# A change to a kernel

A Trainium2 kernel in Tile. Each change is traced through the code before it is run; then its result is given, and at the end why.

## The inputs

From the reference program:

~~~python
D_MODEL = 1024
BATCH = 1
SEQ = 1024
DEPTH = 1
CTX_LEN = 256
GRID_W = 64
EPS = 1e-6
N_MOD = 6
A_WIDTH = D_MODEL
A_GROUPS = 8
A_GROUP_DIM = A_WIDTH // A_GROUPS
A_CHUNK = 128
B_HEADS = 4
B_DK = D_MODEL // 2 // B_HEADS
B_DV = D_MODEL // B_HEADS
B_QK_WIDTH = B_HEADS * B_DK
B_V_WIDTH = B_HEADS * B_DV
GATE_RANK = 16
GATE_TEMP = 16.0
GLA_CHUNK = 64
D_FF = ((8 * D_MODEL // 3 + 255) // 256) * 256
IN_SIZES = (A_WIDTH, A_WIDTH, B_QK_WIDTH, B_QK_WIDTH, B_V_WIDTH, B_V_WIDTH,
            GATE_RANK, GATE_RANK, D_MODEL, D_MODEL)
kernel_name = "hybrid_gmlp_gla_diffusion_block"
_first_inputs = setup_inputs
_narrow_inputs = setup_inputs
~~~

The reference program's inputs, by name, type and shape:

~~~text
x: float32 [1, 1024, 1024]
c: float32 [1, 1024]
ctx: float32 [1, 256, 1024]
c_ctx: float32 [1024]
w_ada: float32 [1, 1024, 6144]
b_ada: float32 [1, 6144]
norm1_g: float32 [1, 1024]
w_in: float32 [1, 1024, 7200]
ln_v_g: float32 [1, 1024]
ln_v_b: float32 [1, 1024]
w_spatial: float32 [1, 8, 128, 128]
b_spatial: float32 [1, 8, 128]
w_alpha_f: float32 [1, 16, 512]
b_alpha_f: float32 [1, 512]
w_alpha_b: float32 [1, 16, 512]
b_alpha_b: float32 [1, 512]
gla_norm_g: float32 [1, 1024]
w_branch_a: float32 [1, 1024, 1024]
w_branch_b: float32 [1, 1024, 1024]
w_out: float32 [1, 1024, 1024]
norm2_g: float32 [1, 1024]
w_ffn_in: float32 [1, 1024, 5632]
w_ffn_out: float32 [1, 2816, 1024]
final_norm_g: float32 [1024]
~~~

## The kernel

This version passes the check below. Parts that the changes do not touch are left out, as marked.

~~~python
from contextlib import ExitStack
import concourse.bass as bass
import concourse.tile as tile
from concourse import mybir
from concourse.masks import make_identity
from concourse._compat import with_exitstack
F32 = mybir.dt.float32
F32R = mybir.dt.float32r
U32 = mybir.dt.uint32
AF = mybir.ActivationFunctionType
ALU = mybir.AluOpType
AX = mybir.AxisListType
PSUM = bass.MemoryType.PSUM
P = 128
T = 1024
TC = 256
D = 1024
KT = D // P
NT = T // P
NTC = TC // P
HEADS = 4
DV = 256
EPS = 1e-6
C_U, C_V, C_Q, C_K, C_VV, C_R, C_AF, C_GA, C_GB = 0, 1024, 2048, 2560, 3072, 4096, 5120, 5152, 6176
DFF = 2816
NF = DFF // P
@with_exitstack
def block_kernel(
    ctx: ExitStack,
    tc: tile.TileContext,
    x,
    c,
    ctx_in,
    c_ctx,
    w_ada,
    b_ada,
    norm1_g,
# ... lines 38 to 52 left out
    w_ffn_out,
    final_norm_g,
    out,
):
# ... lines 57 to 61 left out
    cst = ctx.enter_context(tc.tile_pool(name="cst", bufs=1))
    slots = ctx.enter_context(tc.tile_pool(name="slots", bufs=40))
    wraw = ctx.enter_context(tc.tile_pool(name="wraw", bufs=3))
    wspl = ctx.enter_context(tc.tile_pool(name="wspl", bufs=4))
    scope = ctx.enter_context(ExitStack())
    small = scope.enter_context(tc.tile_pool(name="small", bufs=2))
    dram = ctx.enter_context(tc.tile_pool(name="dram", bufs=1, space=bass.MemoryType.DRAM))
    psm = ctx.enter_context(tc.tile_pool(name="psm", bufs=4, space=PSUM))
    psg = ctx.enter_context(tc.tile_pool(name="psg", bufs=4, space=PSUM))
    uid = [0]
    def nm(s):
        uid[0] += 1
        return f"{s}_{uid[0]}"
    def slot(shape, dt=F32):
        return slots.tile(shape, dt, tag="s", name=nm("s"))
    def bank(shape=(P, 512)):
        return psm.tile(list(shape), F32, tag="m", name=nm("m"))
    def gbank(shape=(P, 512)):
        return psg.tile(list(shape), F32, tag="g", name=nm("g"))
    def f(ap):
        return ap.bitcast(F32)
    ident = cst.tile([P, P], F32, name="ident")
    make_identity(nc, ident)
    prow_c = cst.tile([16, P], F32, name="prow_c")
    nc.sync.dma_start(prow_c[0:8, :], c[0].rearrange("(k p) -> k p", p=P))
    nc.sync.dma_start(prow_c[8:16, :], c_ctx.rearrange("(k p) -> k p", p=P))
    prow = cst.tile([48, P], F32, name="prow")
# ... lines 89 to 94 left out
    for n2 in range(2):
        nc.gpsimd.dma_start(brow[n2], b_ada[0:1, n2 * 1024:(n2 + 1) * 1024])
    sel = cst.tile([1, 4], F32, name="sel")
    nc.vector.memset(sel[:, 0:2], 1.0)
    nc.vector.memset(sel[:, 2:4], 0.0)
    ones = cst.tile([P, P], F32, name="ones")
    nc.vector.memset(ones, 1.0)
    nhalf = cst.tile([P, 8], F32, name="nhalf")
    nc.vector.memset(nhalf, -0.5)
    mtmp = slot([P, 2, P])
    mask_up = cst.tile([P, P], U32, name="mask_up")
    mask_lo = cst.tile([P, P], U32, name="mask_lo")
    nc.gpsimd.affine_select(out=mtmp[:, 0, :], in_=ones, pattern=[[1, P]], compare_op=ALU.is_ge, fill=0.0, base=0, channel_multiplier=-1)
    nc.gpsimd.affine_select(out=mtmp[:, 1, :], in_=ones, pattern=[[-1, P]], compare_op=ALU.is_ge, fill=0.0, base=0, channel_multiplier=1)
    nc.vector.tensor_copy(mask_up, mtmp[:, 0, :])
    nc.vector.tensor_copy(mask_lo, mtmp[:, 1, :])
    gab = slot([P, KT, 32])
    nc.gpsimd.dma_start(gab, w_in[:, C_AF:C_AF + 32].rearrange("(k p) f -> p k f", p=P))
    wg = slot([P, 512])
    nc.gpsimd.memset(wg, 0.0)
    for d, wa in enumerate((w_alpha_f[0], w_alpha_b[0])):
        for q in range(3):
            nc.gpsimd.dma_start(wg[64 * d + 16 * q:64 * d + 16 * q + 16, :], wa)
    wsc = slot([P, 2, 512], F32R)
    wgt, scanm = wsc[:, 0, :], wsc[:, 1, :]
    sm = slot([P, 512])
    nc.gpsimd.memset(sm, 1.0)
    nc.gpsimd.memset(sm.rearrange("p (c t) -> p c t", t=64)[:, :, 0:1], 0.0)
    nc.gpsimd.tensor_copy(scanm, sm)
    attzt = slot([P, 2, 512])
    nc.gpsimd.memset(attzt, 0.0)
    attz = [attzt[:, i, :] for i in range(2)]
    ptp = gbank()
    nc.tensor.transpose(ptp[:, :16], prow_c, ident[:16, :16])
    cs = cst.tile([P, KT, 2], F32, name="cs")
# ... lines 130 to 133 left out
    cs4 = cst.tile([P, KT, 4], F32R, name="cs4")
    nc.vector.tensor_copy(cs4[:, :, 0:2], cs)
    nc.vector.tensor_sub(cs4[:, :, 2:4], cs, f(cs4[:, :, 0:2]))
    pcol = cst.tile([P, 48], F32, name="pcol")
    n1c, n2c, lngc, lnbc, glac = (pcol[:, 8 * i:8 * i + 8] for i in range(5))
    bac = (pcol[:, 40:44], pcol[:, 44:48])
    def rstd_of(ss, n, width):
        r = small.tile([P, 8], F32, tag="rstd", name=nm("rstd"), bufs=6)
        nc.vector.tensor_scalar(r[:, :n], ss, 1.0 / width, EPS, op0=ALU.mult, op1=ALU.add)
        nc.gpsimd.tensor_tensor(r[:, :n], r[:, :n], nhalf[:, :n], op=ALU.pow)
        return r
    def rms_scaled(xt, dst=None):
        if dst is None:
            dst = slot([P, D])
        ss = small.tile([P, 1], F32, tag="ss", name=nm("ss"), bufs=4)
        nc.scalar.activation(dst, xt, AF.Square, accum_out=ss)
        r = rstd_of(ss, 1, D)
        nc.vector.tensor_scalar(dst, xt, r[:, 0:1], None, op0=ALU.mult)
        return dst
    def modulate_T(xn_tiles, ks, dst, scale, shift, flip):
        n = P * len(xn_tiles)
        pt = gbank()
        for i, k in enumerate(ks):
            for j, xt in enumerate(xn_tiles):
                nc.tensor.transpose(pt[:, i * n + j * P:i * n + (j + 1) * P], xt[:, k * P:(k + 1) * P], ident)
        for i, k in enumerate(ks):
            src, hi_ap, lo_ap = pt[:, i * n:(i + 1) * n], dst(0, k), dst(1, k)
            raw = small.tile([P, 512], F32, tag="raw", name=nm("raw"), bufs=4)
            nc.scalar.activation(hi_ap, src, AF.Identity, bias=shift(k), scale=scale(k))
            nc.vector.tensor_scalar(raw[:, :n], src, scale(k), shift(k), op0=ALU.mult, op1=ALU.add)
            (nc.gpsimd if flip(k) else nc.vector).tensor_sub(lo_ap, raw[:, :n], f(hi_ap))
    class Fm:
        def __init__(self, halves=2):
            self.t = [[[] for _ in range(KT // 2)] for _ in range(2)]
            for _ in range(halves):
                self.more()
        def more(self):
            for part in range(2):
                for k in range(KT // 2):
                    self.t[part][k].append(slot([P, 2, 512], F32R))
        def get(self, part, k, t0, n):
            h, o = divmod(t0, 512)
            return self.t[part][k // 2][h][:, k % 2, o:o + n]
    def normed(xs, fm_get, scale, shift):
        for t0 in range(0, len(xs), 4):
            grp = xs[t0:t0 + 4]
            w = P * len(grp)
            each = 512 // w
            for k in range(0, KT, each):
                modulate_T(grp, range(k, k + each), lambda part, k: fm_get(part, k, t0 * P, w), scale, shift, lambda k: k % 2 == 1)
    hc = [[slot([P, 4, TC], F32R) for _ in range(2)] for _ in range(2)]
    def hc_get(part, k, t0, n):
        return hc[part][k // 4][:, k % 4, t0:t0 + n]
    lo_sub = [None]
    def split_w(raw, shape, pool=None):
        if pool is None:
            hi = wspl.tile(shape, F32R, tag="w", name=nm("whi"))
            lo = wspl.tile(shape, F32R, tag="w", name=nm("wlo"))
        else:
            hi, lo = slot(shape, F32R), slot(shape, F32R)
        nc.scalar.copy(hi, raw)
        lo_sub[0] = nc.vector.tensor_sub(lo, raw, f(hi)).ins
        return hi, lo
    def raw_w(shape):
        return wraw.tile(shape, F32, tag="r", name=nm("wr"))
    first = [None]
    def load_in_order(dst, src):
        if first[0] is None:
            first[0] = nc.sync.dma_start(dst, src).ins
        else:
            with tc.issue_after(first[0]):
                first[0] = nc.sync.dma_start(dst, src).ins
    nload = [0]
    def load_w(dst, src):
        nload[0] += 1
        if nload[0] <= 3:
            load_in_order(dst, src)
        else:
            with tc.issue_after(first[0]):
                nc.sync.dma_start(dst, src)
    def load_fm(w, c0):
        raw = raw_w([P, KT, P])
        load_w(raw, w[:, c0:c0 + P].rearrange("(k p) f -> p k f", p=P))
        return split_w(raw, [P, KT, P])
    PASS = ((0, 0), (0, 1), (1, 0))
    def mm_fm(ps, ws, get, t0, n, nk=KT):
        for k in range(nk):
            for i, (a, b) in enumerate(PASS):
                nc.tensor.matmul(ps, ws[a][:, k, :], get(b, k, t0, n), start=k == 0 and i == 0, stop=k == nk - 1 and i == 2)
    def tm_unit(w, c0, get, nt, evac):
        banks = [bank((P, 2, 256)) for _ in range(nt // 2)]
        for kh in range(2):
            raw = raw_w([P, 4, 256])
            load_w(raw, w[kh * 512:(kh + 1) * 512, c0:c0 + 256].rearrange("(k p) f -> p k f", p=P))
            ws = split_w(raw, [P, 4, 256])
            for tp, ps in enumerate(banks):
                for j in range(2):
                    for k in range(4):
                        for i, (a, b) in enumerate(PASS):
                            nc.tensor.matmul(
                                ps[:, j, :], get(b, 4 * kh + k, (2 * tp + j) * P, P), ws[a][:, k, :],
                                start=kh == 0 and j == 0 and k == 0 and i == 0, stop=kh == 1 and k == 3 and i == 2, skip_group_check=True,
                            )
                if kh == 1:
                    evac(ps, tp)
    def fm_unit(w, c0, get, evac, halves=(0, 1)):
        ws = load_fm(w, c0)
        for h in halves:
            ps = bank()
            mm_fm(ps, ws, get, h * 512, 512)
            evac(ps, h)
        return ws
    def rows_of(src, n):
        tiles = []
        for t in range(n):
            xt = slot([P, D])
            load_in_order(xt, src[t * P:(t + 1) * P, :])
            tiles.append(xt)
        return tiles
    pada = [bank((4, 512)) for _ in range(4)]
    for n2 in range(2):
        for h in range(2):
            nc.tensor.matmul(pada[2 * n2 + h], sel, brow[n2][:, h * 512:(h + 1) * 512], start=True, stop=False)
    graw = raw_w([P, KT, P])
    nc.vector.memset(graw, 0.0)
    for k in range(KT):
        for n2 in range(2):
            w = slot([P, 1024])
            load_in_order(w, w_ada[k * P:(k + 1) * P, n2 * 1024:(n2 + 1) * 1024])
            ws = split_w(w, [P, 1024], pool=True)
            for h in range(2):
                for a in range(2):
# ... lines 266 to 278 left out
    def aft_evac(dst, ps):
        nc.scalar.copy(dst, ps)
        for d in range(2):
            sl = slice(64 * d + 32, 64 * d + 64)
            nc.vector.tensor_sub(dst[sl], ps[sl], f(dst[sl]))
# ... lines 284 to 293 left out
    sh1 = cst.tile([P, 8, 2], F32, name="sh1")
    s1 = cst.tile([P, 8, 2], F32, name="s1")
# ... lines 296 to 302 left out
    msk = small.tile([P, 2, 2], F32, tag="msk", name="msk", bufs=1)
# ... lines 304 to 313 left out
    ps = bank()
# ... lines 315 to 321 left out
        ps = bank()
        mm_fm(ps[:, :TC], ws, hc_get, 0, TC)
        nc.scalar.copy(kc[:, h, :], ps[:, :TC])
        def evac(ps, tp, h=h):
            if h == 0:
                xl.extend(rows_of(x, NT))
                xl[:4] = [rms_scaled(t) for t in xl[:4]]
            for j in range(2):
                nc.scalar.copy(vc[j][:, h, :], ps[:, j, :])
# ... lines 331 to 336 left out
    def log_gates(d, pieces):
# ... lines 338 to 352 left out
        lt = small.tile([P, T // 64], F32, tag="lt", name=nm("lt"), bufs=4)
        nc.vector.tensor_copy(lt, e.rearrange("p (c t) -> p c t", t=64)[:, :, 63 if d == 0 else 0])
        return e, gt, lt
    def gates(d, pieces):
        e, gt, lt = log_gates(d, pieces)
        e4 = e.rearrange("p (s c t) -> p s c t", c=2, t=64)[:, :, d, :]
        l2 = lt.rearrange("p (s c) -> p s c", c=2)[:, :, d]
        nc.vector.tensor_sub(e4, e4, l2.unsqueeze(2).to_broadcast([P, NT, 64]))
        nc.scalar.activation(gt, e, AF.Exp, scale=1.0 / 16)
        nc.scalar.activation(e, e, AF.Exp, scale=-1.0 / 16)
        return lt, gt, e
    def kv_products(kmat, sls, vs):
        ptr = gbank()
        kt = small.tile([P, 2, P], F32, tag="kt", name=nm("kt"), bufs=2)
        for j, sl in enumerate(sls):
            nc.tensor.transpose(ptr[:, j * P:(j + 1) * P], kmat[:, sl], ident)
        nc.scalar.copy(kt[:, :len(sls), :], ptr[:, :P * len(sls)])
        pkv = gbank((P, 2, DV))
        for j, vt in enumerate(vs):
            nc.tensor.matmul(pkv[:, j, :], kt[:, j, :], vt, start=j == 0, stop=True, skip_group_check=True)
        return pkv
    def seq(n):
        return slice(n * P, (n + 1) * P)
    aft = slot([P, T], F32R)
    for h in range(2):
        ps = bank()
# ... lines 379 to 381 left out
    def gate_b(h):
        for fo in (2 * h, 2 * h + 1):
            def evac(ps, hf, fo=fo):
                sl = slice(hf * 512, (hf + 1) * 512)
                sr = small.tile([P, 512], F32, tag="raw", name=nm("sr"), bufs=4)
                nc.scalar.activation(sr, ps, AF.Silu)
                nc.vector.tensor_mul(braw[fo][:, sl], braw[fo][:, sl], sr)
            fm_unit(w_in, C_R + fo * P, hT.get, evac)
    def head_gates(h):
        eqs, eks, dec = [], [], []
        for d in range(2):
            lt, eq, ek = gates(d, [(h, aft[:, o:o + 512], o) for o in (0, 512)])
            eqs.append(eq)
            eks.append(ek)
            dc = small.tile([P, NT], F32, tag="dec", name=nm("dec"), bufs=4)
            nc.vector.tensor_add(dc[:, :NT - 1], lt[:, 1:2 * NT - 2:2], lt[:, 2:2 * NT:2])
            nc.vector.tensor_copy(dc[:, NT - 1:NT], lt[:, 0:1] if d == 0 else lt[:, 2 * NT - 1:2 * NT])
            nc.scalar.activation(dc, dc, AF.Exp, scale=1.0 / 16)
            dec.append(dc)
        return eqs, eks, dec
    def head_products(h, eqs, eks):
        def times(es, scale):
            def evac(ps, hf):
                for e in es:
                    sl = e[:, hf * 512:(hf + 1) * 512]
                    nc.vector.scalar_tensor_tensor(sl, ps, scale, sl, op0=ALU.mult, op1=ALU.mult)
            return evac
        v = [slot([P, 4, DV]) for _ in range(2)]
        tm_unit(w_in, C_VV + h * DV, hT.get, NT, lambda ps, tp: nc.scalar.copy(v[tp // 2][:, 2 * (tp % 2):2 * (tp % 2) + 2, :], ps))
        fm_unit(w_in, C_K + h * P, hT.get, times(eks, 1.0))
        fm_unit(w_in, C_Q + h * P, hT.get, times(eqs, float(P) ** -0.5))
        return v
    def head(h, qq, kk, dec, v, between):
        def vt(n):
            return v[n // 4][:, n % 4, :]
        last = [None]
        def in_order(emit):
            if last[0] is None:
                last[0] = emit().ins
            else:
                with tc.issue_after(last[0]):
                    last[0] = emit().ins
        store = [[slot([P, 4, DV]) for _ in range(2)] for _ in range(2)]
        def mst(d, n):
            return store[d][n // 4][:, n % 4, :]
# ... lines 427 to 432 left out
        def keys_T(d, ns):
            ptr = gbank()
            kt = small.tile([P, 2, P], F32, tag="kt", name=nm("kt"), bufs=2)
            def emit():
                for j, n in enumerate(ns):
                    r = nc.tensor.transpose(ptr[:, j * P:(j + 1) * P], kk[d][:, seq(n)], ident)
                return r
            in_order(emit)
            nc.scalar.copy(kt[:, :len(ns), :], ptr[:, :P * len(ns)])
            return kt
        def advance(d, ns, kt):
            pkv = gbank((P, 2, DV))
            def emit():
                for j, n in enumerate(ns):
                    r = nc.tensor.matmul(pkv[:, j, :], kt[:, j, :], vt(n), start=j == 0, stop=True, skip_group_check=True)
                return r
            in_order(emit)
            for j, n in enumerate(ns):
                n2 = n + 1 - 2 * d
                t = small.tile([P, DV], F32, tag="nst", name=nm("nst"), bufs=3)
                nc.vector.tensor_add(t, pkv[:, j, :], mst(d, n))
                nc.vector.tensor_scalar(mst(d, n2), t, dec[d][:, min(n, n2):min(n, n2) + 1], None, op0=ALU.mult)
        kts = []
        for i in range(len(groups) + 1):
            if i < len(groups):
                kts.append(keys_T(*groups[i]))
            if i >= 1:
                advance(*groups[i - 1], kts[i - 1])
        between()
        rb = [slot([P, T]) for _ in range(2)]
        def scores(hf):
            for d, mask in ((0, mask_up), (1, mask_lo)):
                pa = gbank((P, 4, P))
                def emit():
                    for j in range(4):
                        sl = seq(4 * hf + j)
                        r = nc.tensor.matmul(pa[:, j, :], kk[d][:, sl], qq[d][:, sl], start=j == 0, stop=True, skip_group_check=True)
                    return r
                in_order(emit)
                nc.vector.copy_predicated(
                    out=attz[d].rearrange("p (s i) -> p s i", i=P), mask=mask.unsqueeze(1).to_broadcast([P, 4, P]), data=pa
                )
            att = small.tile([P, 4, P], F32, tag="raw", name=nm("att"), bufs=4)
            nc.vector.tensor_add(att.rearrange("p s i -> p (s i)"), attz[0], attz[1])
            return att
        def outputs(jp, att):
            po = gbank((P, 2, DV))
            def emit():
                for j in range(2):
                    n = 2 * jp + j
                    nc.tensor.matmul(po[:, j, :], qq[1][:, seq(n)], mst(1, n), start=j == 0, stop=False, skip_group_check=True)
                    nc.tensor.matmul(po[:, j, :], qq[0][:, seq(n)], mst(0, n), start=False, stop=False, skip_group_check=True)
                for j in range(2):
                    n = 2 * jp + j
                    r = nc.tensor.matmul(po[:, j, :], att[:, n % 4, :], vt(n), start=False, stop=True, skip_group_check=True)
                return r
            in_order(emit)
            on = small.tile([P, 2, DV], F32, tag="raw", name=nm("on"), bufs=4)
            ss = small.tile([P, 2], F32, tag="ss2", name=nm("ss2"))
# ... lines 492 to 497 left out
        def outputs_T(jp, on):
            pt = gbank((P, 2, DV))
            def emit():
                for fo in range(2):
                    for j in range(2):
                        r = nc.tensor.transpose(pt[:, fo, j * P:(j + 1) * P], on[:, j, fo * P:(fo + 1) * P], ident)
                return r
            in_order(emit)
            for fo in range(2):
                nc.vector.tensor_scalar(rb[fo][:, 2 * jp * P:2 * (jp + 1) * P], pt[:, fo, :], glac[:, 2 * h + fo:2 * h + fo + 1], None, op0=ALU.mult)
        atts = [scores(0), scores(1)]
        ons = []
        for jp in range(5):
            if jp < 4:
                ons.append(outputs(jp, atts[jp // 2]))
            if jp >= 1:
                outputs_T(jp - 1, ons[jp - 1])
# ... lines 515 to 517 left out
    for d in range(2):
        ek, _, lt = log_gates(d, [(h, aftc, h * TC) for h in range(HEADS)])
        left = small.tile([P, 2 * NT], F32, tag="left", name=nm("left"), bufs=1)
# ... lines 521 to 523 left out
        ek3 = ek.rearrange("p (c t) -> p c t", t=64)
        nc.vector.tensor_sub(ek3, left.unsqueeze(2).to_broadcast([P, 2 * NT, 64]), ek3)
        nc.scalar.activation(ek, ek, AF.Exp, scale=1.0 / 16)
        nc.vector.tensor_mul(ek, ek, kc.rearrange("p h t -> p (h t)"))
        dc = small.tile([P, HEADS], F32, tag="dcc", name=nm("dcc"))
        nc.scalar.activation(dc, t2[:, :, d].rearrange("p (h n) -> p h n", n=NTC)[:, :, 1 - d], AF.Exp, scale=1.0 / 16)
        order = (0, 1) if d == 0 else (1, 0)
        for h in range(HEADS):
            pkv = kv_products(ek, [seq(2 * h + n) for n in order], [vc[n][:, h, :] for n in order])
            m = small.tile([P, DV], F32, tag="nst", name=nm("nst"), bufs=3)
# ... lines 534 to 536 left out
    for h in range(HEADS):
        now, ahead = ahead, None
        def between():
            global_next.append(head_gates(h + 1) if h + 1 < HEADS else None)
        global_next = []
        head(h, *now, v, between)
        ahead = global_next[0]
        if ahead:
            v = head_products(h + 1, *ahead[:2])
    def split_act(raw):
        hi, lo = slot([P, T], F32R), slot([P, T], F32R)
        nc.scalar.copy(hi, raw)
        nc.vector.tensor_sub(lo, raw, f(hi))
        return hi, lo
    bs = []
# ... lines 552 to 554 left out
    def act_get(lst):
        return lambda part, k, t0, n: lst[k][part][:, t0:t0 + n]
    def ada_cols(chunk, dst):
        acc = slot([P, D])
        nc.vector.memset(acc, 0.0)
        nc.gpsimd.dma_start(acc[0:1, :], b_ada[0:1, chunk * D:(chunk + 1) * D])
        for k in range(KT):
            w = raw_w([P, D])
# ... lines 563 to 565 left out
        for hf in range(2):
            pb = gbank((P, 4, P))
            nc.tensor.matmul(pb, ones, acc[:, hf * 512:(hf + 1) * 512], start=True, stop=True)
            t = small.tile([P, 4, P], F32, tag="raw", name=nm("adat"), bufs=4)
            nc.vector.tensor_mul(t, pb, ident.unsqueeze(1).to_broadcast([P, 4, P]))
            nc.vector.tensor_reduce(dst[:, 4 * hf:4 * hf + 4], t, axis=AX.X, op=ALU.add)
    def row_of(col):
        row = slot([P, D])
        for hf in range(2):
            pb = gbank((P, 4, P))
            for j in range(4):
                k = 4 * hf + j
                nc.tensor.matmul(pb[:, j, :], col[:, k:k + 1].to_broadcast([P, P]), ident, start=j == 0, stop=True, skip_group_check=True)
            nc.vector.tensor_copy(row[:, hf * 512:(hf + 1) * 512], pb.rearrange("p j i -> p (j i)"))
        return row
    mods = [cst.tile([P, 8], F32, name=f"mod{i}") for i in range(4)]
    ada = (step for i in range(4) for step in ada_cols(2 + i, mods[i]))
    y = []
    for fo in range(KT):
        sg = slot([P, T])
        fm_unit(w_in, C_GB + fo * P, hT.get, lambda ps, hf: nc.scalar.activation(sg[:, hf * 512:(hf + 1) * 512], ps, AF.Sigmoid))
        [next(ada, None) for _ in range(3 if fo else 0)]
        def evac(ps, hf):
            sl = slice(hf * 512, (hf + 1) * 512)
            nc.vector.tensor_mul(sg[:, sl], ps, sg[:, sl])
        fm_unit(w_branch_b, fo * P, act_get(bs), evac)
        [next(ada, None) for _ in range(2)]
        y.append(sg)
    next(ada, None)
    g1, sh2, s2, g2 = mods
    nc.vector.tensor_scalar(s2, s2, 1.0, None, op0=ALU.add)
    nc.vector.tensor_mul(s2, s2, n2c)
# ... lines 598 to 600 left out
    for hf in range(2):
        pt = gbank((P, 4, P))
        for j in range(4):
            nc.tensor.transpose(pt[:, j, :], wsp[:, 4 * hf + j, :], ident)
        nc.scalar.copy(wspT[:, 4 * hf:4 * hf + 4, :], pt)
    bsp = slot([P, 8, P])
    nc.gpsimd.dma_start(bsp.rearrange("p g q -> p (g q)"), b_spatial[0].rearrange("g q -> (g q)").partition_broadcast(P))
    for hf in range(2):
        pb = gbank((P, 4, P))
        nc.tensor.matmul(pb, ones, wspT[:, 4 * hf:4 * hf + 4, :], start=True, stop=True)
        for j in range(4):
            g = 4 * hf + j
            nc.vector.scalar_tensor_tensor(bsp[:, g, :], pb[:, j, :], lnbc[:, g:g + 1], bsp[:, g, :], op0=ALU.mult, op1=ALU.add)
    KH = NF // 2
    lh, rh = slice(0, 512), slice(512, 1024)
    wsum = [{n: dram.tile([P, 512], F32, name=f"ws{n}{k}", tag=f"ws{n}{k}") for n in ("T1", "T2", "T3", "T4")} for k in range(KH)]
    def weight_sums():
        for k in range(KH):
            top, low = slot([P, D]), slot([P, D])
            nc.sync.dma_start(top, w_ffn_out[k * P:(k + 1) * P, :])
            nc.sync.dma_start(low, w_ffn_out[(k + KH) * P:(k + KH + 1) * P, :])
            b11, b12, b21, b22 = top[:, lh], top[:, rh], low[:, lh], low[:, rh]
            nc.vector.tensor_sub(b12, b22, b12)
            nc.vector.tensor_add(b11, b12, b11)
# ... lines 625 to 631 left out
    stats = small.tile([P, NT, 4, 6], F32, tag="bst", name="bst", bufs=1)
    for gp in range(4):
        def evac(ps, tp):
            t = vg[gp][tp // 2][:, 2 * (tp % 2):2 * (tp % 2) + 2, :]
            nc.scalar.activation(t, ps, AF.Gelu)
            for j in range(2):
                nc.vector.bn_stats(stats[:, 2 * tp + j, gp, :], t[:, j, :])
        [next(wsums, None) for _ in range(3)]
        tm_unit(w_in, C_V + gp * 256, hT.get, NT, evac)
    mv = small.tile([P, NT, 2], F32, tag="mv", name="mv", bufs=1)
    for tt in range(NT):
        nc.vector.bn_aggr(mv[:, tt, :], stats[:, tt])
    r = rstd_of(mv[:, :, 1], NT, 1.0)
    shift = small.tile([P, NT], F32, tag="shift", name="shift", bufs=1)
    nc.vector.scalar_tensor_tensor(shift, mv[:, :, 0], -1.0, r, op0=ALU.mult, op1=ALU.mult)
    for gp in range(4):
        for tt in range(NT):
            t = vg[gp][tt // 4][:, tt % 4, :]
            if tt % 2:
                nc.scalar.activation(t, t, AF.Identity, bias=shift[:, tt:tt + 1], scale=r[:, tt:tt + 1])
            else:
                nc.vector.tensor_scalar(t, t, mv[:, tt, 0:1], r[:, tt:tt + 1], op0=ALU.subtract, op1=ALU.mult)
    as_ = [None] * KT
    late = {}
    for g in range(8):
        halves = []
        def evac(ps, hf):
            u = small.tile([P, 512], F32, tag="raw", name=nm("u"), bufs=4)
            nc.scalar.activation(u, ps, AF.Gelu)
            halves.append(u)
        fm_unit(w_in, C_U + g * P, hT.get, evac)
        if g < 4:
            as_[g] = slot([P, T], F32R), slot([P, T], F32R)
        elif g < 7:
            late[g] = slot([P, T])
        for hf in range(2):
            pm = gbank((P, 4, P))
            for j in range(4):
                nc.tensor.matmul(
                    pm[:, j, :], vg[g // 2][hf][:, j, (g % 2) * P:(g % 2) * P + P], wspT[:, g, :], start=j == 0, stop=True, skip_group_check=True
                )
            mx = small.tile([P, 4, P], F32, tag="raw", name=nm("mx"), bufs=4)
            nc.vector.scalar_tensor_tensor(mx, pm, lngc[:, g:g + 1], bsp[:, g, :].unsqueeze(1).to_broadcast([P, 4, P]), op0=ALU.mult, op1=ALU.add)
            mx = mx.rearrange("p s i -> p (s i)")
            sl = slice(hf * 512, (hf + 1) * 512)
            a = late[g][:, sl] if g in late else mx
            nc.vector.tensor_mul(a, halves[hf], mx)
            halves[hf] = a
        if g == 7:
            for i, u in late.items():
                as_[i] = split_act(u)
            as_[g] = slot([P, T], F32R), slot([P, T], F32R)
        if g not in late:
            for hf, a in enumerate(halves):
                hi, lo = (t[:, hf * 512:(hf + 1) * 512] for t in as_[g])
                nc.scalar.copy(hi, a)
                nc.vector.tensor_sub(lo, a, f(hi))
    def gate_a(fo):
        sg = []
        def evac(ps, hf):
            sg.append(small.tile([P, 512], F32, tag="raw", name=nm("sg"), bufs=4))
            nc.scalar.activation(sg[hf], ps, AF.Sigmoid)
        fm_unit(w_in, C_GA + fo * P, hT.get, evac)
        return sg
    def out_weights(n):
        cols = slice(n * 512, (n + 1) * 512)
        parts = []
        for kp in range(KT // 2):
            raw = raw_w([P, 2, 512])
            nc.sync.dma_start(raw, w_out[kp * 256:(kp + 1) * 256, cols].rearrange("(k p) f -> p k f", p=P))
            (nc.vector if kp % 2 else nc.gpsimd).tensor_mul(raw, raw, g1r[:, cols].unsqueeze(1).to_broadcast([P, 2, 512]))
            parts.append(split_w(raw, [P, 2, 512], pool=True))
        return parts
    nxt = gate_a(0)
    for fo in range(KT):
        sg, nxt = nxt, gate_a(fo + 1) if fo + 1 < KT else None
        if fo + 2 == KT:
            g1r = row_of(g1)
        def evac(ps, hf):
            sl = slice(hf * 512, (hf + 1) * 512)
            nc.vector.tensor_mul(sg[hf], ps, sg[hf])
            nc.vector.tensor_add(y[fo][:, sl], y[fo][:, sl], sg[hf])
        fm_unit(w_branch_a, fo * P, act_get(as_), evac)
        if fo + 2 == KT:
            wo = out_weights(0)
    yF = Fm()
    for hf in range(2):
        for k in range(KT):
            hi, lo = (yF.get(part, k, hf * 512, 512) for part in range(2))
            nc.scalar.copy(hi, y[k][:, hf * 512:(hf + 1) * 512])
            nc.vector.tensor_sub(lo, y[k][:, hf * 512:(hf + 1) * 512], f(hi))
    def pe(ins):
        return tc.keep_in_program_order(ins)
    x2d = [dram.tile([P, D], F32, name=f"x2d{tt}", tag=f"x2d{tt}") for tt in range(NT)]
    x2, xns = [], []
    def project(n, tt, wo):
        cols = slice(n * 512, (n + 1) * 512)
        if n == 0:
            xt = slot([P, D])
            nc.sync.dma_start(xt, x[tt * P:(tt + 1) * P, :])
            x2.append(xt)
        xt = x2[tt]
        ps = bank()
        for k in range(KT):
            for i, (a, b) in enumerate(PASS):
                pe(nc.tensor.matmul(ps, yF.get(b, k, tt * P, P), wo[k // 2][a][:, k % 2, :], start=k == 0 and i == 0, stop=k == KT - 1 and i == 2))
        nc.vector.tensor_add(xt[:, cols], xt[:, cols], ps)
        if n == 1:
            xn = slot([P, D])
            rms_scaled(xt, xn)
            xns.append(xn)
            nc.sync.dma_start(x2d[tt], xt)
    blk = [[None, None], [None, None]]
    def block_T(t, get_bank):
        for j in range(2):
            blk[j][t] = [slot([P, 2, 512]) for _ in range(2)]
        for k in range(KT):
            pt = get_bank()
            for i in range(4):
                pe(nc.tensor.transpose(pt[:, i * P:(i + 1) * P], xns[4 * t + i][:, k * P:(k + 1) * P], ident))
            dst = blk[k // 4][t][(k % 4) // 2][:, k % 2, :]
            if k % 2:
                nc.vector.tensor_scalar(dst, pt, s2[:, k:k + 1], sh2[:, k:k + 1], op0=ALU.mult, op1=ALU.add)
            else:
                nc.scalar.activation(dst, pt, AF.Identity, bias=sh2[:, k:k + 1], scale=s2[:, k:k + 1])
    def parts_of(raw, shape=(P, 2, 512)):
        hi, lo = slot(list(shape), F32R), slot(list(shape), F32R)
        nc.scalar.copy(hi, raw)
        nc.vector.tensor_sub(lo, raw, f(hi))
        return hi, lo
    def combined(op, xs, ys, eng):
        out = []
        for i, (a, b) in enumerate(zip(xs, ys)):
            o = slot([P, 2, 512])
            getattr(eng[i], op)(o, a, b)
            out.append(o)
        return out
    def moving(tiles):
        return [parts_of(t) for t in tiles]
    for tt in range(NT):
        project(0, tt, wo)
    wo = out_weights(1)
    for tt in range(6):
        project(1, tt, wo)
    block_T(0, gbank)
    op_t = {}
    op_t["B11"], op_t["B21"] = moving(blk[0][0]), moving(blk[1][0])
# ... lines 779 to 781 left out
    small = ctx.enter_context(tc.tile_pool(name="small2", bufs=2, reuse_waits="tile"))
    def weights(fi, which=(0, 1)):
        got = []
        for i in which:
            w = raw_w([P, KT, P])
            nc.sync.dma_start(w, w_ffn_in[:, i * DFF + fi * P:i * DFF + (fi + 1) * P].rearrange("(k p) f -> p k f", p=P))
            got.append(w)
        return got
    def weights_a(va):
        hi, lo = split_w(va, [P, KT, P])
        return {"A11": (hi[:, 0:4, :], lo[:, 0:4, :]), "A12": (hi[:, 4:8, :], lo[:, 4:8, :])}
    def weights_s(va, ga, ops, eng):
        a11, a12, a21, a22 = va[:, 0:4, :], va[:, 4:8, :], ga[:, 0:4, :], ga[:, 4:8, :]
        s32, s14 = slot([P, 2, 4, P]), slot([P, 2, 4, P])
        nc.vector.tensor_sub(s32[:, 0], a11, a21)
        nc.vector.tensor_sub(s32[:, 1], a22, s32[:, 0])
        eng.tensor_add(s14[:, 0], s32[:, 1], a11)
        eng.tensor_sub(s14[:, 1], a12, s32[:, 1])
        hi, lo = parts_of(s32, (P, 2, 4, P))
        ops["S3"], ops["S2"] = ((hi[:, i], lo[:, i]) for i in range(2))
        hi, lo = parts_of(s14, (P, 2, 4, P))
        ops["S1"], ops["S4"] = ((hi[:, i], lo[:, i]) for i in range(2))
        both = slot([P, 2, 4, P], F32R)
        nc.scalar.copy(both[:, 0], a22)
        nc.vector.tensor_sub(both[:, 1], a22, f(both[:, 0]))
        ops["A22"] = both[:, 0], both[:, 1]
    def product(ps, wts, mov, start):
        for k in range(4):
            for i, (a, b) in enumerate(PASS):
                pe(nc.tensor.matmul(ps, wts[a][:, k, :], mov[k // 2][b][:, k % 2, :], start=start and k == 0 and i == 0, stop=k == 3 and i == 2, skip_group_check=True))
    actd = [dram.tile([P, T], F32, name=f"actd{fi}", tag=f"actd{fi}") for fi in range(NF)]
    def tmp(s):
        return small.tile([P, 512], F32, tag="ev", name=nm(s), bufs=6)
    def first(q):
        q["A"] = gbank()
        product(q["A"], q["ops"]["A11"], op_t["B11"], True)
        q["p1"] = tmp("p1")
        nc.scalar.copy(q["p1"], q["A"])
    def second(q):
        product(q["A"], q["ops"]["A12"], op_t["B21"], False)
    def rest(q, fi, mid=None):
        ops, p1 = q["ops"], q["p1"]
        X, Y, q7, u3 = bank(), bank(), tmp("q7"), tmp("u3")
        product(X, ops["S3"], op_t["T3"], True)
        nc.scalar.copy(q7, X)
        if mid:
            mid()
        product(X, ops["S2"], op_t["T2"], False)
        nc.vector.tensor_add(u3, X, p1)
        nc.gpsimd.tensor_sub(q7, u3, q7)
        product(Y, ops["S1"], op_t["T1"], True)
        nc.vector.tensor_add(u3, Y, u3)
        nc.scalar.activation(u3, u3, AF.Silu)
        product(X, ops["A22"], op_t["T4"], False)
        nc.vector.tensor_add(p1, X, p1)
        nc.scalar.activation(p1, p1, AF.Silu)
        nc.vector.tensor_mul(p1, p1, q["A"])
        nc.sync.dma_start(actd[fi][:, 0:512], p1)
        product(Y, ops["S4"], op_t["B22"], False)
        nc.vector.tensor_add(q7, Y, q7)
        nc.vector.tensor_mul(q7, q7, u3)
        nc.sync.dma_start(actd[fi][:, 512:1024], q7)
    EARLY = 4
    quads = []
    for fi in range(0, EARLY, 2):
        pair = [{"ops": weights_a(*weights(fi + i, (0,)))} for i in range(2)]
        for q in pair:
            first(q)
        if fi == 0:
            block_T(1, bank)
        for q in pair:
            second(q)
        quads += pair
    b11, b21, b12, b22 = blk[0][0], blk[1][0], blk[0][1], blk[1][1]
    dve = (nc.vector, nc.vector)
    t3 = combined("tensor_sub", b22, b12, dve)
    op_t["T3"] = moving(t3)
    t2 = combined("tensor_add", t3, b11, dve)
    op_t["T2"] = moving(t2)
    weights_s(*weights(0), quads[0]["ops"], nc.vector)
    op_t["T1"] = moving(combined("tensor_sub", b12, b11, dve))
    op_t["T4"] = moving(combined("tensor_sub", b21, t2, dve))
    op_t["B22"] = moving(b22)
    for fi in range(NF):
        if fi < EARLY:
            if fi:
                weights_s(*weights(fi), quads[fi]["ops"], nc.vector)
            rest(quads[fi], fi)
        else:
            va, ga = weights(fi)
            q = {"ops": weights_a(va)}
            weights_s(va, ga, q["ops"], nc.gpsimd)
            first(q)
            rest(q, fi, lambda: second(q))
    g2r = row_of(g2)
    sk = [slot([P, 2, 512]) for _ in range(KH // 2 + 1)]
    def act_q(k, t):
        return actd[k][:, rh if t else lh]
    def w_q(k, n):
        return w_ffn_out[k * P:(k + 1) * P, rh if n else lh]
    nraw = [0]
    def raw_tile(*srcs):
        nraw[0] += 1
        t = raw_w([P, 2, 512]) if nraw[0] % 2 else wspl.tile([P, 2, 512], F32, tag="w", name=nm("wr2"))
        for i, src in enumerate(srcs):
            nc.sync.dma_start(t[:, i, :], src)
        return t
    def operands(name, k):
        k2 = k + KH
        s = sk[k // 2][:, k % 2, :]
        if name == "P1":
            return raw_tile(act_q(k, 0), w_q(k, 0))
        if name == "P2":
            return raw_tile(act_q(k2, 0), w_q(k2, 0))
        if name == "P7":
            t, r = raw_tile(act_q(k, 0), wsum[k]["T3"]), tmp("a21")
            nc.sync.dma_start(r, act_q(k, 1))
            nc.vector.tensor_sub(t[:, 0, :], t[:, 0, :], r)
            nc.scalar.copy(s, t[:, 0, :])
        elif name == "P6":
            t = raw_tile(act_q(k2, 1), wsum[k]["T2"])
            nc.vector.tensor_sub(t[:, 0, :], t[:, 0, :], s)
            nc.scalar.copy(s, t[:, 0, :])
        elif name == "P5":
            t = raw_tile(act_q(k, 0), wsum[k]["T1"])
            nc.vector.tensor_add(t[:, 0, :], t[:, 0, :], s)
        elif name == "P4":
            t = raw_tile(act_q(k2, 1), wsum[k]["T4"])
        else:
            t = raw_tile(act_q(k2, 0), w_q(k2, 1))
            nc.vector.tensor_sub(t[:, 0, :], t[:, 0, :], s)
        return t
    def prepared(name):
        t = operands(name, 0)
        for k in range(KH):
            t, now = operands(name, k + 1) if k + 1 < KH else None, t
            yield parts_of(now)
    def quarter(name, banks, start):
        for k, o in enumerate(prepared(name)):
            for tt in range(4):
                for i, (a, b) in enumerate(PASS):
                    pe(nc.tensor.matmul(banks[tt], o[b][:, 0, tt * P:(tt + 1) * P], o[a][:, 1, :], start=start and k == 0 and i == 0, stop=k == KH - 1 and i == 2, skip_group_check=True))
    def four():
        t = [slot([P, 2, 512]) for _ in range(2)]
        return [t[i // 2][:, i % 2, :] for i in range(4)]
    A, X = [gbank() for _ in range(4)], [bank() for _ in range(4)]
    quarter("P1", A, True)
    p1 = four()
    for tt in range(4):
        nc.scalar.copy(p1[tt], A[tt])
    quarter("P7", X, True)
    q7 = four()
    for tt in range(4):
        nc.scalar.copy(q7[tt], X[tt])
    quarter("P2", A, False)
    fin = []
    fng, junkt = slot([P, D]), slot([P, 2, 512])
    junk = junkt[:, 0, :]
    nc.gpsimd.dma_start(fng, final_norm_g.partition_broadcast(P))
    def residual(tt):
        xt = slot([P, D])
        nc.sync.dma_start(xt, x2d[tt])
        fin.append(xt)
    def join(xt, sl, src):
        t = tmp("gj")
        nc.vector.tensor_mul(t, src, g2r[:, sl])
        nc.vector.tensor_add(xt[:, sl], xt[:, sl], t)
    for tt in range(4):
        residual(tt)
        join(fin[tt], lh, A[tt])
    quarter("P6", X, False)
    u3 = four()
    for tt in range(4):
        nc.vector.tensor_add(u3[tt], X[tt], p1[tt])
        nc.vector.tensor_sub(q7[tt], u3[tt], q7[tt])
        nc.vector.tensor_mul(q7[tt], q7[tt], g2r[:, rh])
        nc.vector.tensor_add(fin[tt][:, rh], fin[tt][:, rh], q7[tt])
    Y = [gbank() for _ in range(4)]
    quarter("P5", Y, True)
    def finish(tt):
        xt = fin[tt]
        ss = small.tile([P, 2], F32, tag="ss", name=nm("ss"), bufs=4)
        for i, sl in enumerate((lh, rh) if tt < 4 else (rh, lh)):
            nc.scalar.activation(junk, xt[:, sl], AF.Square, accum_out=ss[:, i:i + 1])
        nc.vector.tensor_add(ss[:, 0:1], ss[:, 0:1], ss[:, 1:2])
        r = rstd_of(ss[:, 0:1], 1, D)
        for sl in (lh, rh):
            nc.vector.scalar_tensor_tensor(xt[:, sl], xt[:, sl], r[:, 0:1], fng[:, sl], op0=ALU.mult, op1=ALU.mult)
            nc.sync.dma_start(out[tt * P:(tt + 1) * P, sl], xt[:, sl])
    for tt in range(4):
        residual(4 + tt)
        nc.vector.tensor_add(u3[tt], Y[tt], u3[tt])
        join(fin[4 + tt], rh, u3[tt])
    quarter("P4", X, False)
    for tt in range(4):
        nc.vector.tensor_add(p1[tt], X[tt], p1[tt])
        join(fin[4 + tt], lh, p1[tt])
        finish(4 + tt)
    o = list(prepared("P3"))
    for tt in range(4):
        for k in range(KH):
            for i, (a, b) in enumerate(PASS):
                pe(nc.tensor.matmul(Y[tt], o[k][b][:, 0, tt * P:(tt + 1) * P], o[k][a][:, 1, :], start=False, stop=k == KH - 1 and i == 2, skip_group_check=True))
        join(fin[tt], rh, Y[tt])
        finish(tt)
_INS = [
    "x", "c", "ctx", "c_ctx", "w_ada", "b_ada", "norm1_g", "w_in", "ln_v_g", "ln_v_b", "w_spatial", "b_spatial",
    "w_alpha_f", "b_alpha_f", "w_alpha_b", "b_alpha_b", "gla_norm_g", "w_branch_a", "w_branch_b", "w_out",
    "norm2_g", "w_ffn_in", "w_ffn_out", "final_norm_g",
]
_OUTS = [((1, 1024, 1024), "float32")]
def kernel(**inputs):
    import numpy as _np
    import concourse.bacc as _bacc
    import concourse.tile as _tile
    from concourse import mybir as _mybir
    from concourse.bass_utils import run_bass_kernel_spmd as _run
    nc = _bacc.Bacc("TRN2", target_bir_lowering=False, num_devices=1)
    arrays, args = {}, []
    for name in _INS:
        a = _np.ascontiguousarray(inputs[name])
        arrays[f"in_{name}_dram"] = a
        args.append(nc.dram_tensor(f"in_{name}_dram", a.shape, _mybir.dt.from_np(a.dtype), kind="ExternalInput").ap())
    for i, (shape, dtype) in enumerate(_OUTS):
        dt = _mybir.dt.from_np(_np.dtype(dtype))
        args.append(nc.dram_tensor(f"out_{i}_dram", shape, dt, kind="ExternalOutput").ap())
    with _tile.TileContext(nc) as tc:
        block_kernel(tc, *args)
    r = _run(nc, [arrays], core_ids=[0])
    got = tuple(r.results[0][f"out_{i}_dram"] for i in range(len(_OUTS)))
    return got[0]
~~~

## The check

Each version is built for the chip and then run in the instruction-level simulator with its race detector on. The run must end, and the outputs must be finite and agree with the reference within bounds. A version can fail by a data race, a semaphore race, a deadlock, NaN or inf, wrong values, a read of memory that it has not written, or a refusal by the build. The simulator fills memory that was never written with NaN and refuses most reads of bytes that still belong to an earlier tile. Tile gives a tile its slot at its first write; tiles of one tag take their slots in the order in which the code first writes them, while other ready work may be reordered; a deadlock over slots is found when the kernel is built. The race detector takes semaphore waits and drains, with what follows from them, as order. Queue order serves between TensorE's matmuls and transposes, except in the row-tile case below; on another engine it does not order a compute instruction's write after an earlier compute instruction's read, whatever the distance. It also counts as data races, when nothing orders them, two engines on one PSUM bank and 32-partition quadrant, reads included; two matmuls from different row tiles of one tiling mode into one bank and quadrant; and two Pool instructions in which different Q7 cores both read or both write the same 16 partitions, the cores being counted from each operand's start partition. A wait on an engine's compute instruction covers its earlier compute instructions. Most reads of SBUF or PSUM bytes last written under another tensor's name are refused, padding included.

## Change 1, to the kernel above

~~~diff
--- before.py
+++ after.py
@@ -1,3 +1,4 @@
+import itertools
 from contextlib import ExitStack
 import concourse.bass as bass
 import concourse.tile as tile
@@ -699,7 +700,6 @@
         for kp in range(KT // 2):
             raw = raw_w([P, 2, 512])
             nc.sync.dma_start(raw, w_out[kp * 256:(kp + 1) * 256, cols].rearrange("(k p) f -> p k f", p=P))
-            (nc.vector if kp % 2 else nc.gpsimd).tensor_mul(raw, raw, g1r[:, cols].unsqueeze(1).to_broadcast([P, 2, 512]))
             parts.append(split_w(raw, [P, 2, 512], pool=True))
         return parts
     nxt = gate_a(0)
@@ -735,7 +735,9 @@
         for k in range(KT):
             for i, (a, b) in enumerate(PASS):
                 pe(nc.tensor.matmul(ps, yF.get(b, k, tt * P, P), wo[k // 2][a][:, k % 2, :], start=k == 0 and i == 0, stop=k == KT - 1 and i == 2))
-        nc.vector.tensor_add(xt[:, cols], xt[:, cols], ps)
+        t = small.tile([P, 512], F32, tag="raw", name=nm("g1p"), bufs=4)
+        nc.vector.tensor_mul(t, ps, g1r[:, cols])
+        nc.vector.tensor_add(xt[:, cols], xt[:, cols], t)
         if n == 1:
             xn = slot([P, D])
             rms_scaled(xt, xn)
@@ -862,18 +864,6 @@
     op_t["T1"] = moving(combined("tensor_sub", b12, b11, dve))
     op_t["T4"] = moving(combined("tensor_sub", b21, t2, dve))
     op_t["B22"] = moving(b22)
-    for fi in range(NF):
-        if fi < EARLY:
-            if fi:
-                weights_s(*weights(fi), quads[fi]["ops"], nc.vector)
-            rest(quads[fi], fi)
-        else:
-            va, ga = weights(fi)
-            q = {"ops": weights_a(va)}
-            weights_s(va, ga, q["ops"], nc.gpsimd)
-            first(q)
-            rest(q, fi, lambda: second(q))
-    g2r = row_of(g2)
     sk = [slot([P, 2, 512]) for _ in range(KH // 2 + 1)]
     def act_q(k, t):
         return actd[k][:, rh if t else lh]
@@ -916,48 +906,44 @@
         for k in range(KH):
             t, now = operands(name, k + 1) if k + 1 < KH else None, t
             yield parts_of(now)
-    def quarter(name, banks, start):
-        for k, o in enumerate(prepared(name)):
+    gen, early = prepared("P1"), []
+    for fi in range(NF):
+        if fi < EARLY:
+            if fi:
+                weights_s(*weights(fi), quads[fi]["ops"], nc.vector)
+            rest(quads[fi], fi)
+        else:
+            va, ga = weights(fi)
+            q = {"ops": weights_a(va)}
+            weights_s(va, ga, q["ops"], nc.gpsimd)
+            first(q)
+            rest(q, fi, lambda: second(q))
+            if fi == NF - 2:
+                g2r = row_of(g2)
+                early = [next(gen)]
+    def quarter(gen, banks, start, side=(), per=2):
+        side = list(side)
+        for k, o in enumerate(gen):
             for tt in range(4):
                 for i, (a, b) in enumerate(PASS):
                     pe(nc.tensor.matmul(banks[tt], o[b][:, 0, tt * P:(tt + 1) * P], o[a][:, 1, :], start=start and k == 0 and i == 0, stop=k == KH - 1 and i == 2, skip_group_check=True))
+            if k >= 1:
+                for _ in range(per):
+                    if side:
+                        side.pop(0)()
+        for s in side:
+            s()
     def four():
         t = [slot([P, 2, 512]) for _ in range(2)]
         return [t[i // 2][:, i % 2, :] for i in range(4)]
-    A, X = [gbank() for _ in range(4)], [bank() for _ in range(4)]
-    quarter("P1", A, True)
-    p1 = four()
-    for tt in range(4):
-        nc.scalar.copy(p1[tt], A[tt])
-    quarter("P7", X, True)
-    q7 = four()
-    for tt in range(4):
-        nc.scalar.copy(q7[tt], X[tt])
-    quarter("P2", A, False)
-    fin = []
-    fng, junkt = slot([P, D]), slot([P, 2, 512])
-    junk = junkt[:, 0, :]
-    nc.gpsimd.dma_start(fng, final_norm_g.partition_broadcast(P))
     def residual(tt):
         xt = slot([P, D])
         nc.sync.dma_start(xt, x2d[tt])
-        fin.append(xt)
+        return xt
     def join(xt, sl, src):
         t = tmp("gj")
         nc.vector.tensor_mul(t, src, g2r[:, sl])
         nc.vector.tensor_add(xt[:, sl], xt[:, sl], t)
-    for tt in range(4):
-        residual(tt)
-        join(fin[tt], lh, A[tt])
-    quarter("P6", X, False)
-    u3 = four()
-    for tt in range(4):
-        nc.vector.tensor_add(u3[tt], X[tt], p1[tt])
-        nc.vector.tensor_sub(q7[tt], u3[tt], q7[tt])
-        nc.vector.tensor_mul(q7[tt], q7[tt], g2r[:, rh])
-        nc.vector.tensor_add(fin[tt][:, rh], fin[tt][:, rh], q7[tt])
-    Y = [gbank() for _ in range(4)]
-    quarter("P5", Y, True)
     def finish(tt):
         xt = fin[tt]
         ss = small.tile([P, 2], F32, tag="ss", name=nm("ss"), bufs=4)
@@ -968,16 +954,45 @@
         for sl in (lh, rh):
             nc.vector.scalar_tensor_tensor(xt[:, sl], xt[:, sl], r[:, 0:1], fng[:, sl], op0=ALU.mult, op1=ALU.mult)
             nc.sync.dma_start(out[tt * P:(tt + 1) * P, sl], xt[:, sl])
-    for tt in range(4):
-        residual(4 + tt)
+    fin, got = {}, {}
+    def later(fn, *tiles):
+        return [lambda tt=tt: fn(tt) for tt in range(4)]
+    A, X = [gbank() for _ in range(4)], [bank() for _ in range(4)]
+    quarter(itertools.chain(early, gen), A, True)
+    p1 = four()
+    quarter(prepared("P7"), X, True, later(lambda tt: nc.scalar.copy(p1[tt], A[tt])), 1)
+    q7 = four()
+    quarter(prepared("P2"), A, False, later(lambda tt: nc.scalar.copy(q7[tt], X[tt])), 1)
+    fng, junkt = slot([P, D]), slot([P, 2, 512])
+    junk = junkt[:, 0, :]
+    nc.gpsimd.dma_start(fng, final_norm_g.partition_broadcast(P))
+    def c11(tt):
+        fin[tt] = residual(tt)
+        join(fin[tt], lh, A[tt])
+    quarter(prepared("P6"), X, False, later(c11), 1)
+    u3 = four()
+    Y = [gbank() for _ in range(4)]
+    def u3_of(tt):
+        nc.vector.tensor_add(u3[tt], X[tt], p1[tt])
+    def u2_of(tt):
+        nc.vector.tensor_sub(q7[tt], u3[tt], q7[tt])
+        join(fin[tt], rh, q7[tt])
+    quarter(prepared("P5"), Y, True, later(u3_of) + later(u2_of), 1)
+    def c22(tt):
+        fin[4 + tt] = residual(4 + tt)
         nc.vector.tensor_add(u3[tt], Y[tt], u3[tt])
         join(fin[4 + tt], rh, u3[tt])
-    quarter("P4", X, False)
-    for tt in range(4):
+    quarter(prepared("P4"), X, False, later(c22), 1)
+    def c21(tt):
         nc.vector.tensor_add(p1[tt], X[tt], p1[tt])
         join(fin[4 + tt], lh, p1[tt])
         finish(4 + tt)
-    o = list(prepared("P3"))
+    side = later(c21)
+    o = []
+    for k, parts in enumerate(prepared("P3")):
+        o.append(parts)
+        if k >= 2 and side:
+            side.pop(0)()
     for tt in range(4):
         for k in range(KH):
             for i, (a, b) in enumerate(PASS):
~~~

### Trace

Step 1. Hunks in order.
- `import itertools` is added.
- `out_weights` loses its `tensor_mul` by `g1r`.
- `project` gains a tile `t` (pool `small`, tag "raw", bufs=4, [P, 512]), a multiply `t = ps * g1r[:, cols]`, and adds `t` instead of `ps`.
- The `fi` loop and `g2r` move below `prepared`. `sk`, `act_q`, `raw_tile` and `operands` now stand before the loop. `gen = prepared("P1")` is stepped once at `fi == NF - 2`, after `g2r = row_of(g2)`. This touches tags "r", "w", "s" and "g".
- `quarter` takes a generator and a list of side callbacks.
- The tail's evacuations (`p1`, `q7`, `c11`, `u3_of`, `u2_of`, `c22`, `c21`) become side callbacks. `fin` becomes a dict.

Step 2. Scaling by g1. Does `g1r` exist before `project` reads it? `g1r = row_of(g1)` runs at fo = 6, and `project(0, 0, wo)` comes after the fo loop. `row_of` writes both 512-column halves. `g1r[:, cols]` scales output columns, and the removed multiply scaled the columns of `w_out` for the same `cols`, so the mathematics is equal. The new multiply has one PSUM input and one SBUF input on VectorE; the PSUM page of the Trainium skill allows at most one PSUM tensor input there. `split_w` now reads `raw` straight from its DMA, whose whole [P, 2, 512] is written. This closes.

Step 3. Tag "raw" and pool `small` in `project`. The tile is 2 KiB, the same size as the other "raw" tiles, so the pool does not grow. `t` is written and read in adjacent instructions, so four buffers rotate without a hold. Lines 779 to 781 are left out, and `project` for tt = 6 and 7 is not otherwise printed; the rebinding of `small` stands after those lines, and `rms_scaled` inside `project` already draws on `small`. Nothing printed contradicts this.

Step 4. Does the longer life of `g1r` exhaust the 40 slots?
- In the project(0) run: `yF` 16, `wo` 8, `x2` 8, `g1r` 1, which is 33.
- `out_weights(1)` wants 8 more, making 41. The last one waits for an old `wo` tile, whose readers, the project(0) matmuls, are already emitted and depend on nothing later. The old code had 40, since `g1r` was last read by the removed multiply.
- In project(1): 16 + 8 + 8 + 1, plus one `xn`, is 34. Each `x2` tile is released as its `xn` is made and stored.
- After tt = 5 the first half of `yF` is free (its last reader is tt = 3): 8 + 8 + 2 + 6 + 1 = 25. `block_T(0)` adds 4 and then frees 4 `xns`; `moving` adds 8, giving 33.
No hold reaches 40 with a release that lies later in the code.

Step 5. The early step at fi = 20 (NF = 22, so the `else` branch). `next(gen)` runs `operands("P1", 0)`, `operands("P1", 1)`, then `parts_of` of tile 0. It reads `actd[0]` and `actd[1]`, written by `rest` at fi = 0 and 1. All of these are Tile's DRAM tiles, so the read waits. `w_ffn_out` is an input. `tmp` is not used for P1.

Step 6. Rings around that step.
- Tag "r", bufs 3: va20, ga20, P1_0, va21, ga21. P1_0 is freed by `parts_of` before fi = 21; va21 takes va20's slot, whose readers are emitted.
- Tag "w", bufs 4: hi20, lo20, P1_1, hi21, lo21. lo21 needs hi20's release, and its readers `first` and `second` of fi = 20 are already emitted. P1_1 stays until the second `next(gen)`, and P1_3 then takes lo20's slot. P1_5 comes after P1_1's reader.
- Tag "s": seven `op_t` operands at 4 tiles are 28; `weights_s` takes 2 + 4 + 1 = 7; `g2r` 1; the early parts 2. At fi = 20 that is 38. At fi = 21 the seven of fi = 20 free themselves, giving 38 again.
- Tag "g", bufs 4: A20, pb0, pb1, A21, then the four of `A`. Every earlier holder has its readers emitted first.
The `row_of` matmuls lie outside `pe`, but they read only `g2` and `ident`, and the earlier holders of their banks have their readers emitted first, so no cycle arises. `sk` taken before the loop costs nothing, since a slot comes with the first write, in P7.

Step 7. Generator order. `itertools.chain(early, gen)` yields k = 0 from `early` and 1 to 10 from `gen`, so `start` falls on k = 0 and `stop` on k = 10 of KH = 11. Each `prepared` is exhausted before the next one begins, so `sk` goes P7 write, P6 read and rewrite, P5 read, P3 read, as before.

Step 8. Side callbacks and PSUM values, one call per k from k = 1.
- P7 writes X; sides at k = 1 to 4 copy A into `p1`. P2 accumulates into A only afterwards, so `p1` holds P1 alone.
- P2 writes A; sides copy X (P7) into `q7`. P6 then accumulates into X.
- P6; sides `c11` read A = P1 + P2 into `fin[0..3]`.
- Y takes A's four banks; P5's first matmul waits for the `c11` reads. Sides `u3_of` at k = 1 to 4 read X = P7 + P6, and `u2_of` at k = 5 to 8 gives `u3 - q7`, joined with `rh`.
- P4 accumulates into X after the `u3_of` reads; sides `c22` read Y = P5, before P3 adds to it.
- P3: `c21` at k = 2 to 5, all four popped, reading X with P4.
Does a side touch the bank its quarter writes? In each case the reader's tiles and the writer's tiles are different full-bank tiles, and Tile orders accesses on one bank. The lambda binds `tt=tt`. The sums equal the old ones.

Step 9. Slots in the P3 loop. The whole of `o` is 22. Holding everything would be `fin` 8 + `fng` 1 + `g2r` 1 + `junkt` 1 + `p1` 2 + `sk` 6 + 22 = 41, which would not fit. But `c21` ends at k = 5, when `o` holds 12: 19 + 12 = 31. `finish(4 + tt)` then stores and releases four `fin` tiles, and `p1` goes too: 4 + 3 + 6 + 22 = 35 at the end. This suspicion falls on the pop at `k >= 2`.

Step 10. Names and first reads. `fng` is loaded before P6 and read in `finish`; `fin[tt]` is set in `c11` before `u2_of`, and `fin[4 + tt]` in `c22` before `c21`. `g2r` is set at fi = 20, before every `join`. `junk` is written by the Square activation. The pieces of `sk` read by P6 were written in P7, the sole used half of `sk[5]` included.

Step 11. No fault was found. The riskiest new access is the P1 preparation drawn into the FFN loop, which holds a "w" tile and two slots across fi = 21; 38 of 40 slots and the already emitted readers of hi20 close it. The unseen lines 779 to 781 leave a small doubt. The forecast is a pass.

Verdict before the run: it passes the check (chance of passing: 88 in 100).

### Result

The version passed the check. It also gave the right result on a Trainium2 chip.

## Why change 1 passed

A near version deadlocked:

~~~text
DeadlockException: Deadlock detected!
Tile wr_1810_12171 (needed by I-12172, InstDMACopy from kernel.py::877) is waiting for a slot of tag 'r' of pool 'wraw' (bufs=3); all of that tag's slots are held by wr_1786_12029, wr_1794_12076, wr_1802_12124.
Tile wr2_1814_12194 (needed by I-12195, InstDMACopy from kernel.py::877) is waiting for a slot of tag 'w' of pool 'wspl' (bufs=4); all of that tag's slots are held by wr2_1784_12022, wr2_1790_12052, wr2_1798_12100, wr2_1806_12148.
Tile g_1780_12008 (needed by I-12009, InstMatmult from kernel.py::579) is waiting for a slot of tag 'g' of pool 'psg' (bufs=4); all of that tag's slots are held by g_1738_11790, g_1739_11791, g_1740_11792, g_1741_11793.
[cut]
~~~

From that version to this one:

~~~diff
--- before.py
+++ after.py
@@ -919,4 +919,7 @@
             first(q)
             rest(q, fi, lambda: second(q))
+            if fi == NF - 2:
+                g2r = row_of(g2)
+                early = [next(gen)]
     def quarter(gen, banks, start, side=(), per=2):
         side = list(side)
@@ -957,5 +960,4 @@
     A, X = [gbank() for _ in range(4)], [bank() for _ in range(4)]
     quarter(itertools.chain(early, gen), A, True)
-    g2r = row_of(g2)
     p1 = four()
     quarter(prepared("P7"), X, True, later(lambda tt: nc.scalar.copy(p1[tt], A[tt])), 1)
~~~

The easiest place to break is where `g2r = row_of(g2)` is emitted. `row_of` takes one `gbank()` per half, from a pool of four banks. `A, X = [gbank() for _ in range(4)], [bank() for _ in range(4)]` then takes all four and keeps them through P1 and P2. The last readers of A are in `c11`, whose `join` computes `nc.vector.tensor_mul(t, src, g2r[:, sl])`.

The near version emitted `g2r = row_of(g2)` after P1 had filled A. `row_of` then needed a bank that A releases only after `c11`, and `c11` needed `g2r`: a cycle. The message agrees: `g_1780_12008`, needed by a matmul, waits for tag 'g', held by four consecutive tiles, `g_1738_11790` to `g_1741_11793`. Counting from the marked lines 563 to 565, with one more for `import itertools`, line 579 is `row_of`'s matmul, so the waiting tile is its bank. The four holders, named one after another before it, fit A. The waits on 'r' and 'w' are likely prefetches stuck behind this; the message is cut.

This version emits `g2r = row_of(g2)` at `if fi == NF - 2:`, before A's first write, when earlier bank holders have readers that need nothing later. The other added line, `early = [next(gen)]`, takes no bank. The deciding rule comes from the stated slot rule, the code and the message: a full tag waits for a release, and that release must not need the waiting tile.

The trace in hindsight. Step 6 decided it: "pb0, pb1, A21, then the four of `A`" puts `row_of` before A, and step 10 adds that `g2r` precedes every `join`.

Step 9 is false in "= 41, which would not fit" and "= 35 at the end". P3's `nc.vector.tensor_sub(t[:, 0, :], t[:, 0, :], s)` is the last read of `sk`, so those six tiles are released as the loop goes. The "19 + 12 = 31" at k = 5 is too high for the same reason: three of the six are already released there, which leaves 28. Without the pops the end holds 8 + 3 + 2 + 22 = 35; with them it holds 4 + 3 + 22 = 29. The pop is not what saves the slots.

Step 11 ranked the early P1 preparation riskiest; the near run points to `row_of`'s place. The result settles the doubt over the left-out lines.

To carry over. When a helper that takes PSUM banks is moved near code that holds every bank of that tag, check that the held banks' last readers do not need the helper's own result.
